# A change to a kernel

A Trainium2 kernel in Tile. Each change is traced through the code before it is run; then its result is given, and at the end why.

## The inputs

From the reference program:

~~~python
D_MODEL = 1024
BATCH = 1
SEQ = 512
DEPTH = 2
DEC_BATCH = 8
DEC_SEQ = 8
PAST_LEN = 4096
PAGE_SIZE = 128
N_AB_LAYERS = (DEPTH + 1) // 2
N_CD_LAYERS = DEPTH // 2
PLE_DIM = 256
D_FF = 4 * D_MODEL
CHUNK = 64
EPS = 1e-6
NEG = -1e30
A_HEADS = 4
A_DH = D_MODEL // (2 * A_HEADS)
A_W = A_HEADS * A_DH
CONV_W = 4
B_HEADS = 4
B_DH = D_MODEL // (2 * B_HEADS)
B_W = B_HEADS * B_DH
ROPE_BASE = 10000.0
C_HEADS = 4
C_DK = 128
C_DV = D_MODEL // (2 * C_HEADS)
C_KW = C_HEADS * C_DK
C_W = C_HEADS * C_DV
D_W = D_MODEL - C_W
D_GROUP = 16
D_GROUPS = D_W // D_GROUP
D_STATE = 64
AB_COLS = 4 * A_W + 2 * A_HEADS + 4 * B_W
CD_COLS = 2 * C_KW + 2 * C_W + D_W
kernel_name = 'hybrid_mlstm_retnet_hgrn2_s5_step'
_first_inputs = setup_inputs
_narrow_inputs = setup_inputs
~~~

The reference program's inputs, by name, type and shape:

~~~text
x_prompt: float32 [1, 512, 1024]
x_sample: float32 [8, 8, 1024]
state_mlstm_conv: float32 [1, 8, 3, 1024]
state_mlstm_C: float32 [1, 8, 4, 128, 128]
state_mlstm_n: float32 [1, 8, 4, 128]
state_mlstm_m: float32 [1, 8, 4]
state_ret: float32 [1, 8, 4, 128, 128]
state_hgrn: float32 [1, 8, 4, 128, 128]
state_s5_re: float32 [1, 8, 32, 64]
state_s5_im: float32 [1, 8, 32, 64]
p_prompt: float32 [2, 1, 512, 256]
p_sample: float32 [2, 8, 8, 256]
norm_mix: float32 [2, 1024]
norm_ff: float32 [2, 1024]
norm_ple: float32 [2, 1024]
norm_final: float32 [1024]
w_in_ab: float32 [1, 1024, 4104]
b_gate_ab: float32 [1, 8]
conv_w_ab: float32 [1, 4, 1024]
conv_b_ab: float32 [1, 1024]
gn_a: float32 [1, 512]
w_out_ab: float32 [1, 1024, 1024]
w_in_cd: float32 [1, 1024, 2560]
lb_logits: float32 [2, 512]
gn_c: float32 [1, 512]
s5_A_re: float32 [1, 32, 64]
s5_A_im: float32 [1, 32, 64]
s5_log_dt: float32 [1, 32]
s5_B_re: float32 [1, 32, 64, 16]
s5_B_im: float32 [1, 32, 64, 16]
s5_C_re: float32 [1, 32, 16, 64]
s5_C_im: float32 [1, 32, 16, 64]
s5_D: float32 [1, 512]
w_glu: float32 [1, 512, 512]
b_glu: float32 [1, 512]
w_out_cd: float32 [1, 1024, 1024]
w_ff1: float32 [2, 1024, 4096]
w_ff2: float32 [2, 4096, 1024]
w_ple_proj: float32 [2, 256, 1024]
w_ple_gate: float32 [2, 1024, 1024]
~~~

## The kernel

This version passes the check below. Parts that the changes do not touch are left out, as marked.

~~~python
import math
from contextlib import ExitStack, contextmanager
import numpy as np
import concourse.bass as bass
import concourse.tile as tile
from concourse import mybir
F32 = mybir.dt.float32
F32R = mybir.dt.float32r
AF = mybir.ActivationFunctionType
ALU = mybir.AluOpType
AX = mybir.AxisListType
PSUM = bass.MemoryType.PSUM
P = 128
NP = 512
NS = 64
NT = NP + NS
HALF = NT // 2
NB = 8
D = 1024
KD = 8
EPS = 1e-6
NEG = -1e30
ISQ = 128.0 ** -0.5
TT = [(0, 128), (128, 128), (256, 128), (384, 128), (512, 64)]
SEB, SGB, EB = 5,3,5
LOP = "fqig"
MAGIC = 12582912.0
def vec_layout():
    cols, n = {}, 0
    for name, w in (("mix0", 8), ("ff0", 8), ("ple0", 8), ("mix1", 8), ("ff1", 8), ("ple1", 8),
                    ("final", 8), ("gna", 4), ("cw", 32), ("cb", 8), ("gnc", 4), ("lb0", 4),
                    ("lb1", 4), ("bglu", 4)):
        cols[name] = (n, n + w)
        n += w
    return cols, n
VC, NV = vec_layout()
def c0_layout():
    cols, n = {}, 0
    for name, w in (("ident", 128), ("qmask", 128), ("vmask", 8), ("m01", NT), ("negp", 128), ("negs", 64),
                    ("sel", 512), ("cos", NT), ("sin", NT), ("rdec", 512), ("rdecs", 256),
                    ("rint", 512), ("rints", 256), ("rkd", 4), ("rkds", 4)):
        cols[name] = (n, n + w)
        n += w
    return cols, n
C0, NC0 = c0_layout()
NCC = C0["negp"][0]
NCA = C0["cos"][0]
def const0():
    c = np.zeros((P, NC0), np.float32)
    def put(name, a):
        lo, hi = C0[name]
        a = np.asarray(a, np.float32)
        c[:a.shape[0], lo:hi] = a.reshape(a.shape[0], -1)
    i = np.arange(P)
    put("ident", np.eye(P))
    put("negp", np.where(i[:, None] <= i[None, :], 0.0, NEG))
    s = np.arange(NS)
    same = (s[:, None] // 8 == s[None, :] // 8) & (s[:, None] <= s[None, :])
    put("negs", np.where(same, 0.0, NEG))
    qm = np.zeros((NB, NS), np.float32)
    qm[s // 8, s] = 1.0
    put("qmask", np.broadcast_to(qm[:4, :32].reshape(1, -1), (P, 128)))
    put("vmask", qm.T)
    sel = np.zeros((36, 4, P), np.float32)
    for h in range(4):
        sel[h, h] = 1.0
        sel[32 + h, h] = 1.0
    put("sel", sel)
    m = np.ones(NT, np.float32)
    m[0:NP:128] = 0.0
    m[NP::8] = 0.0
    put("m01", np.broadcast_to(m, (P, NT)))
    f = np.float32
    inv = (f(10000.0) ** (-np.arange(64, dtype=f) / f(64))).astype(f)
    pos = np.concatenate([np.arange(NP), 4096 + (np.arange(NS) % 8)]).astype(f)
    ang = (pos[None, :] * inv[:, None]).astype(f).astype(np.float64)
    co, si = np.cos(ang), np.sin(ang)
    put("cos", np.concatenate([co, co], 0))
    put("sin", np.concatenate([si, -si], 0))
    lg = np.log1p(-np.exp2(-5.0 - np.arange(4))).astype(np.float64)
    rel = i[None, :] - i[:, None]
    put("rdec", np.stack([np.where(rel >= 0, np.exp(np.maximum(rel, 0) * g), 0.0) * ISQ for g in lg], 1))
    rs = s[None, :] - s[:, None]
    put("rdecs", np.stack([np.where(same, np.exp(np.maximum(rs, 0) * g), 0.0) * ISQ for g in lg], 1))
    put("rint", np.broadcast_to(np.stack([np.exp((i + 1.0) * g) for g in lg])[None], (P, 4, P)))
    put("rints", np.broadcast_to(np.stack([np.exp((s % 8 + 1.0) * g) for g in lg])[None], (P, 4, NS)))
    put("rkd", np.stack([np.exp((127.0 - i) * g) * ISQ for g in lg], 1))
    put("rkds", np.stack([np.exp((7.0 - s % 8) * g) * ISQ for g in lg], 1))
    return c
def level_masks():
    i = np.arange(P)
    lev = []
    for b in (32, 16, 8, 4, 2, 1):
        m = (i[:, None] // (2 * b) == i[None, :] // (2 * b)) & (i[:, None] % (2 * b) < b)
        lev.append(m[:, i % (2 * b) >= b])
    lev.append(np.eye(P))
    return np.concatenate(lev, 1).astype(np.float32)
NLEV = 6 * 64 + P
RDEC = [(float(np.exp(128 * g)), float(np.exp(8 * g))) for g in np.log1p(-np.exp2(-5.0 - np.arange(4)))]
class Weights:
    def __init__(self):
        self.parts = []
    def add(self, *key):
        self.parts.append(key)
        return len(self.parts) - 1
AB = dict(q=0, k=512, v=1024, o=1536, i=2048, f=2052, rq=2056, rk=2568, rv=3080, rg=3592)
CD = dict(q=0, f=512, i=1024, g=1536, u=2048)
# ... lines 108 to 117 left out
        _, name, layer, c0, k0 = key
# ... lines 119 to 121 left out
        _, name, layer, c0, k0 = key
# ... lines 123 to 128 left out
        _, name, layer, c0, k0 = key
# ... lines 130 to 132 left out
class K:
    def __init__(self, ctx, tc, A, units):
        self.ctx, self.tc, self.nc, self.A, self.units = ctx, tc, tc.nc, A, units
        nc = self.nc
        e = ctx.enter_context
        self.cp = e(tc.tile_pool(name="cp", bufs=1))
        self.rp = e(tc.tile_pool(name="rp", bufs=1))
        self.xp = e(tc.tile_pool(name="xp", bufs=8))
        self.wp = e(tc.tile_pool(name="wp", bufs=2))
        self.np_ = e(tc.tile_pool(name="np", bufs=2))
        self.nn = 0
        self.vec = self.cp.tile([P, NV], F32, name="vec")
        nc.scalar.dma_start(self.vec, A["vec"])
        self.one = self.cp.tile([P, 1], F32, name="one")
        nc.vector.memset(self.one, 1.0)
        self.ones = self.cp.tile([P, P], F32R, name="ones")
        nc.vector.memset(self.ones.bitcast(F32), 1.0)
        self.eps = self.cp.tile([P, 1], F32, name="eps")
        nc.vector.memset(self.eps, EPS)
        nc.scalar.preload_act_table_set("natural_log_exp_and_others")
        self.cc = self.cp.tile([P, NCC], F32, name="cc")
        g = lambda n: self.cc[:, C0[n][0]:C0[n][1]]
        self.ident, self.qmask, self.vmask, self.m01 = g("ident"), g("qmask"), g("vmask")[:NS], g("m01")
        self.lb = self.cp.tile([P, 4], F32, name="lb")
        self.lbB = self.cp.tile([P, 4], F32, name="lbB")
        self.gnh = self.cp.tile([P, 4], F32, name="gnh")
        self.bh = self.cp.tile([P, 4], F32, name="bh")
        self.lev = self.cp.tile([P, NLEV], mybir.dt.uint8, name="lev")
        dp = e(tc.tile_pool(name="dp", bufs=1, space=bass.MemoryType.DRAM))
        dram = lambda n, w: [dp.tile([P, w], F32, name=f"{n}{i}") for i in range(4)]
        self.Ed, self.Gd, self.Td = dram("Ed", 1024), dram("Gd", 1152), dram("Td", 1024)
        self.sud, self.yd = dram("sud", NT), dram("yd", NT)
        self.prd = [dp.tile([P, NT], F32, name=f"prd{i}") for i in range(8)]
        self.Rd = dram("Rd", 3 * 512)
        self.PR = self.rp.tile([P, 32], F32, name="s5PR")
        self.PI = self.rp.tile([P, 32], F32, name="s5PI")
        self.h = [self.rp.tile([P, NT], F32, name=f"h{k}") for k in range(KD)]
    @contextmanager
    def psum(self, nb):
        with self.tc.tile_pool(name="pb", bufs=nb, space=PSUM) as self.pb:
            with self.tc.tile_pool(name="pm", bufs=8 - 2 * nb, space=PSUM) as self.pm:
                yield
    def v(self, name, j):
        return self.vec[:, VC[name][0] + j:VC[name][0] + j + 1]
    lo_pool = False
    def fetch(self, *key):
        i = self.units.add(*key)
        raw = self.wp.tile([P, 8 * P], F32, name=f"wr{i}", tag="wr")
        self.nc.sync.dma_start(raw, self.A["w"][i])
        return raw
    def parts(self, raw, pool=None):
        nc = self.nc
        pool = pool or self.wp
        hi = pool.tile([P, 8 * P], F32R, name="wh", tag="wh")
        lo = pool.tile([P, 8 * P], F32R, name="wl", tag="wl")
        nc.scalar.copy(hi, raw)
        (nc.gpsimd if self.lo_pool else nc.vector).tensor_tensor(lo, raw, hi.bitcast(F32), ALU.subtract)
        return hi.rearrange("p (k n) -> p k n", k=8), lo.rearrange("p (k n) -> p k n", k=8)
    def unit(self, *key, pool=None):
        return self.parts(self.fetch(*key), pool)
    def mm3(self, ps, wh, wl, xh, xl, first, last, halves=(0, 1), bank=None):
        mm = self.nc.tensor.matmul
        for a, b in ((wh, xh), (wh, xl), (wl, xh)):
            for j in halves:
                mm(ps[:, j if bank is None else bank, :HALF], a, b[:, j * HALF:(j + 1) * HALF],
                   start=first and a is wh and b is xh, stop=last and a is wl)
    def bulk(self):
        return self.pb.tile([P, 2, 512], F32, name="pb", tag="pb")
    def cols(self, w, xs, klist=range(8)):
        ps = self.bulk()
        ks = list(klist)
        for i, k in enumerate(ks):
            self.mm3(ps, w[0][:, k], w[1][:, k], xs[i][0], xs[i][1], i == 0, i == len(ks) - 1)
        return ps
    @staticmethod
    def pv(ps):
        return ps[:, :, :HALF]
    @staticmethod
    def sv(t):
        return t.rearrange("p (a b) -> p a b", a=2)
    def split(self, src, scale=None, pool=None):
        pool = pool or self.xp
        hi = pool.tile([P, NT], F32R, name="xh", tag="xh")
        lo = pool.tile([P, NT], F32R, name="xl", tag="xl")
        self.split_into(hi, lo, src, scale)
        return hi, lo
    def split_into(self, hi, lo, src, scale=None):
        nc = self.nc
        if scale is None:
            nc.scalar.copy(hi, src)
            nc.vector.tensor_tensor(lo, src, hi.bitcast(F32), ALU.subtract)
        else:
            nc.scalar.mul(hi, src, scale)
            nc.vector.scalar_tensor_tensor(lo, src, scale, hi.bitcast(F32), ALU.mult, ALU.subtract)
    def newton(self, r, m, t):
        nc = self.nc
        nc.vector.tensor_tensor(t, r, r, ALU.mult)
        nc.vector.scalar_tensor_tensor(t, t, -0.5, m, ALU.mult, ALU.mult)
        return nc.vector.scalar_tensor_tensor(r, t, 1.5, r, ALU.add, ALU.mult)
    def newton_sum(self, r, ps, t):
        nc = self.nc
        nc.vector.tensor_tensor(t, r, r, ALU.mult)
        nc.vector.scalar_tensor_tensor(t, t, -0.5 / D, ps, ALU.mult, ALU.mult)
        return nc.vector.scalar_tensor_tensor(r, t, 1.5, r, ALU.add, ALU.mult)
    def rsqrt(self, r, m, t):
        nc = self.nc
        I32 = mybir.dt.int32
        nc.vector.tensor_scalar(t.bitcast(I32), m.bitcast(I32), 1, None, ALU.logical_shift_right)
        nc.vector.tensor_scalar(r.bitcast(I32), t.bitcast(I32), -1.0, float(0x5f3759df), ALU.mult, ALU.add)
        for _ in range(3):
            ins = self.newton(r, m, t)
        return ins
    def norm(self, g, first=None, dve=False, tables=True):
        nc = self.nc
        xs = []
        r = self.np_.tile([P, NT], F32, name="r", tag="r", bufs=1)
        acc = [self.np_.tile([P, NT], F32, name="sqa", tag="sqa") for _ in range(2)]
        for k in range(KD):
# ... lines 251 to 254 left out
            else:
                t = self.np_.tile([P, NT], F32, name="sq", tag="sq")
# ... lines 257 to 259 left out
        def stat():
            if not done:
                done.append(1)
                if tables:
                    with self.tc.high_priority(400):
                        make()
                else:
                    make()
            return r
        def make():
            tt, stt = nc.vector.tensor_tensor, nc.vector.scalar_tensor_tensor
            hi, lo = (self.np_.tile([P, NT], F32R, name=f"sq{i}", tag="sq") for i in "hl")
# ... lines 272 to 288 left out
    def load(self):
        nc = self.nc
        with self.tc.tile_pool(name="lp", bufs=2) as lp:
# ... lines 292 to 301 left out
            for n2 in range(2):
                for n in range(4):
                    ps = self.cols(ws[n2], self.xple, (2 * n, 2 * n + 1))
                    o = lp.tile([P, NT], F32, name="po", tag="po", bufs=3)
# ... lines 306 to 310 left out
    def embed_in(self, l, pool, eng, xp=None):
        self.xple, ts = [], []
        for k in range(2):
            t = pool.tile([P, NT], F32, name="pin", tag="fu")
            eng.dma_start(t, self.A["pT"][l, k])
            ts.append(t)
        self.xple += [self.split(t, pool=xp or pool) for t in ts]
        return ts
    def finish(self, n0, gate, pt):
        nc = self.nc
        tt, stt = nc.vector.tensor_tensor, nc.vector.scalar_tensor_tensor
        ones = pt.tile([P, P], F32, name="ones", tag="ones", bufs=1)
        nc.vector.memset(ones, 1.0)
        acc = self.np_.tile([P, NT], F32, name="sqa", tag="sqa")
        for k in range(n0):
            if k == 0:
                nc.scalar.activation(acc, self.h[k], AF.Square)
            else:
                t = self.np_.tile([P, NT], F32, name="sq", tag="sq")
# ... lines 330 to 332 left out
        for j in range(2):
            s = slice(j * HALF, (j + 1) * HALF)
            pst = self.pmt()[:, :HALF]
            for n in range(n0, KD):
                last = gate(n, j)
                t = self.np_.tile([P, NT], F32, name="sq", tag="sq")[:, :HALF]
# ... lines 339 to 343 left out
            q, r = (pt.tile([P, HALF], F32, name=f"f{i}", tag=f"f{i}") for i in range(2))
# ... lines 345 to 352 left out
    def ff(self, l, hooks={}):
        nc = self.nc
        xs, r = self.norm(f"ff{l}")
        with self.tc.tile_pool(name=f"ff{l}", bufs=12) as up, self.tc.tile_pool(name=f"fa{l}", bufs=3) as ap:
            for b in range(4):
                us = []
                for n in range(8):
# ... lines 360 to 363 left out
                    u = ap.tile([P, NT], F32, name="fu", tag="fu")
                    nc.vector.scalar_tensor_tensor(self.sv(u), self.pv(ps), 0.0, self.sv(r()), ALU.max, ALU.mult)
                    nc.scalar.activation(u, u, AF.Square)
                    hi = up.tile([P, NT], F32R, name="uh", tag="uh")
                    lo = up.tile([P, NT], F32R, name="ul", tag="ul")
# ... lines 369 to 378 left out
    def ple(self, l, xq=None):
        nc = self.nc
        with self.tc.tile_pool(name=f"pl{l}", bufs=1) as pp, self.tc.tile_pool(name=f"pt{l}", bufs=2) as pt:
            prj = []
            if l == 0:
                for n in range(8):
                    o = pp.tile([P, NT], F32, name=f"prj{n}")
                    nc.sync.dma_start(o, self.prd[n])
                    prj.append(o)
            for n2 in range(2 if l else 0):
                w = self.unit("col2", "w_ple_proj", l, n2 * 512, 0)
                for n in range(4):
                    ps = self.cols(w, self.xple, (2 * n, 2 * n + 1))
                    o = pp.tile([P, NT], F32, name=f"prj{n2 * 4 + n}")
# ... lines 393 to 395 left out
            for n in range(8 if l == 0 else 4):
                w = self.unit("col", "w_ple_gate", l, n * P, 0)
                ps = self.cols(w, xs)
                z = pt.tile([P, NT], F32, name="z", tag="z")
# ... lines 400 to 405 left out
            with self.tc.tile_pool(name="wf", bufs=4) as wf:
                ws = [self.unit("col", "w_ple_gate", l, n * P, 0, pool=wf) for n in range(4, 8)]
                banks = {}
                def gate(n, j):
# ... lines 410 to 416 left out
                    z = pt.tile([P, NT], F32, name="z", tag="z")[:, :HALF]
# ... lines 418 to 423 left out
    def out_proj(self, name, k0, xs):
        nc = self.nc
        for n2 in range(4):
            w = self.unit("col4", name, 0, n2 * 256, k0)
            for n in range(2):
                ps = self.cols(w, xs, range(4 * n, 4 * n + 4))
                i = n2 * 2 + n
                nc.vector.tensor_tensor(self.sv(self.h[i]), self.sv(self.h[i]), self.pv(ps), ALU.add)
    def pmt(self):
        return self.pm.tile([P, 512], F32, name="pm", tag="pm")
    def transposes(self, src, n=P):
        nc = self.nc
        a, b = self.pmt(), self.pmt()
        for i, (t0, tn) in enumerate(TT):
            dst = a[:tn, i * n:(i + 1) * n] if i < 4 else b[:tn, :n]
            nc.tensor.transpose(dst, src[:n, t0:t0 + tn], self.ident[:n, :n])
        return a, b
    def gate_products(self, xs, mp):
        ps = self.cols(self.gate_w, xs)
        gv = mp.tile([4, 10], F32, name="gv")
        self.nc.scalar.dma_start(gv, self.A["gv"])
        return ps, gv
    def gate_rows(self, ps, r, gv, mp):
        nc = self.nc
        gi = mp.tile([4, NT], F32, name="gi")
        self.gR = mp.tile([P, NT], F32, name="gR")
        nc.gpsimd.memset(self.gR, 0.0)
        lf = self.gR[0:4]
        pv, rv = self.pv(ps), self.sv(r)
        nc.vector.tensor_tensor(self.sv(lf), pv[32:36], rv[32:36], ALU.mult)
        nc.vector.tensor_tensor(self.sv(gi), pv[0:4], rv[0:4], ALU.mult)
        return gi, lf, gv
    def gates(self, g, mq, mp):
        nc = self.nc
        gi, lf, gv = g
        e = mp.tile([4, NT], F32, name="ge")
# ... lines 460 to 466 left out
        b = mp.tile([4, NT], F32, name="gb")
        nc.vector.tensor_tensor_scan(b, self.m01[:4], lf, 0.0, ALU.mult, ALU.add)
        i2 = mp.tile([4, NT], F32, name="gi2")
# ... lines 470 to 475 left out
        m = mp.tile([4, NT], F32, name="gm")
        nc.vector.tensor_tensor_scan(m, lf, i2, 0.0, ALU.add, ALU.max)
        mo = mp.tile([4, 9], F32, name="gmo")
# ... lines 479 to 481 left out
        mprev = mp.tile([4, 4], F32, name="gmp")
# ... lines 483 to 486 left out
        R = self.gR
        X = mq.tile([36, 2, NT], F32R, name="gX")
# ... lines 489 to 491 left out
        cs = lambda t: t[:, NP:].rearrange("p (c t) -> p c t", c=8)
        tt(cp(R[32:36]), cp(R[0:4]), cp(al)[:, :, 127:128].to_broadcast([4, 4, 128]), ALU.add)
        tt(cs(R[32:36]), cs(R[0:4]), cs(al)[:, :, 7:8].to_broadcast([4, 8, 8]), ALU.add)
        ts(R[64:68], m, -1.0, None, ALU.mult)
        x1 = e
        tt(cp(x1), cp(al), mprev.unsqueeze(2).to_broadcast([4, 4, 128]), ALU.add)
        tt(cs(x1), cs(al), m0.unsqueeze(2).to_broadcast([4, 8, 8]), ALU.add)
        for j, t in enumerate((al, x1)):
            nc.vector.tensor_copy(X[0:4, j], t)
            tt(X[32:36, j], t, X[0:4, j].bitcast(F32), ALU.subtract)
        cols = mq.tile([P, 5, 12], F32, name="gcols")
        ps = self.pmt()
        for i, (t0, tn) in enumerate(TT):
            nc.tensor.transpose(ps[:tn, i * 68:(i + 1) * 68], R[:68, t0:t0 + tn], self.ident[:68, :68])
        pp = ps[:, :340].rearrange("p (i c) -> p i c", i=5)
        for a, n in ((slice(0, 4), P), (slice(4, 5), NS)):
            nc.vector.tensor_copy(cols[:n, a, 0:4], pp[:n, a, 0:4])
            nc.scalar.activation(cols[:n, a, 4:8], pp[:n, a, 32:36], AF.Exp)
# ... lines 510 to 512 left out
    def conv(self, ps, r, j, hp):
        nc = self.nc
        ext = hp.tile([P, NP + 3 + 88], F32, name="ext", tag="ext")
        pe = ext[:, :NP + 3]
        se = ext[:, NP + 3:].rearrange("p (b t) -> p b t", b=NB)
        nc.gpsimd.memset(pe[:, :3], 0.0)
        nc.gpsimd.tensor_copy(se[:, :, :3], self.cst[:, j])
        tt = nc.vector.tensor_tensor
        tt(pe[:, 3:3 + HALF], ps[:, 0, :HALF], r[:, :HALF], ALU.mult)
        tt(pe[:, 3 + HALF:], ps[:, 1, :NP - HALF], r[:, HALF:NP], ALU.mult)
        tt(se[:, :, 3:], ps[:, 1, NP - HALF:HALF].rearrange("p (b t) -> p b t", b=NB),
           r[:, NP:].rearrange("p (b t) -> p b t", b=NB), ALU.mult)
        nc.gpsimd.tensor_copy(self.cop[:, j], pe[:, NP:NP + 3])
        nc.gpsimd.tensor_copy(self.cos_[:, j], se[:, :, 8:11])
        acc = hp.tile([P, NT], F32, name="acc", tag="acc", bufs=4)
        for o, i in ((acc[:, :NP], lambda q: pe[:, q:q + NP]),
                     (acc[:, NP:].rearrange("p (b t) -> p b t", b=NB), lambda q: se[:, :, q:q + 8])):
            nc.vector.tensor_scalar(o, i(0), self.v("cw", 4 * j), self.v("cb", j), ALU.mult, ALU.add)
            for q in range(1, 4):
                nc.vector.scalar_tensor_tensor(o, i(q), self.v("cw", 4 * j + q), o, ALU.mult, ALU.add)
        sg = hp.tile([P, NT], F32, name="sg", tag="sg")
# ... lines 534 to 536 left out
    def c(self, name):
        lo, hi = C0[name]
        if hi <= NCA:
            return self.c0[:, lo - NCC:hi - NCC]
        return self.c0b[:, lo - NCA:hi - NCA]
    def mlstm_in(self, h, xs, r, hp):
# ... lines 543 to 546 left out
        ps = self.cols(self.unit("col", "w_in_ab", 0, AB["v"] + h * P, 0), xs)
        vT = hp.tile([P, NT], F32, name="vT", tag="vT")
        tt(self.sv(vT), self.pv(ps), self.sv(r), ALU.mult)
        ps = self.cols(self.unit("col", "w_in_ab", 0, AB["o"] + h * P, 0), xs)
        oT = hp.tile([P, NT], F32, name="oT", tag="oT", bufs=2)
# ... lines 552 to 554 left out
    def mlstm(self, h, ins, cols, X, hp):
# ... lines 556 to 558 left out
        V = hp.tile([P, 5, 132], F32, name="V", tag="V", bufs=2)
        nc.gpsimd.memset(V[:, :, 128:129], 1.0)
        self.evac_tm(V, self.transposes(vT))
        O = hp.tile([P, 5, P], F32, name="O", tag="O")
        po = self.transposes(oT)
        ts(O[:, 0:4], po[0].rearrange("p (a b) -> p a b", a=4), 1.0, None, ALU.add)
        ts(O[:NS, 4], po[1][:NS, :P], 1.0, None, ALU.add)
        Kt = hp.tile([P, 5, P], F32, name="Kt", tag="Kt", bufs=2)
        pk = self.transposes(kT)
        for i, (t0, tn) in enumerate(TT):
            src = pk[0][:, i * P:(i + 1) * P] if i < 4 else pk[1][:tn, :P]
            nc.scalar.mul(Kt[:tn, i], src, cols[:tn, i, 4 + h:5 + h])
        sel = self.sel[:, h]
        W = hp.tile([P, NT], F32, name="W", tag="W", bufs=2)
        wi = hp.tile([P, NT], F32, name="wi", tag="wi")
        pa, px, pz = self.pmt(), self.pmt(), self.pmt()
        nc.tensor.matmul(pa, sel, X[:, 0, :NP], start=True, stop=True)
        nc.tensor.matmul(px, sel, X[:, 1, :NP], start=True, stop=True)
        nc.tensor.matmul(pz[:, 0:NS], sel, X[:, 0, NP:], start=True, stop=True)
        nc.tensor.matmul(pz[:, NS:2 * NS], sel, X[:, 1, NP:], start=True, stop=True)
        c4 = lambda t: t.rearrange("p (c t) -> p c t", c=4)
        tt(c4(W[:, :NP]), c4(pa), self.c("negp").unsqueeze(1).to_broadcast([P, 4, P]), ALU.add)
        tt(W[:NS, NP:], pz[:NS, :NS], self.c("negs")[:NS], ALU.add)
        nc.scalar.activation(wi[:, :NP], px, AF.Exp)
        nc.scalar.activation(wi[:, NP:], pz[:, NS:2 * NS], AF.Exp)
        for i, (t0, tn) in enumerate(TT):
            nc.scalar.activation(W[:tn, t0:t0 + tn], W[:tn, t0:t0 + tn], AF.Exp, bias=cols[:tn, i, h:h + 1])
        pa, pz = self.pmt(), self.pmt()
        for i, (t0, tn) in enumerate(TT):
            dst = pa[:, t0:t0 + tn] if i < 4 else pz[:tn, :tn]
            nc.tensor.matmul(dst, kT[:, t0:t0 + tn], qT[:, t0:t0 + tn], start=True, stop=True)
        stt(W[:, :NP], pa, 0.25 * ISQ, W[:, :NP], ALU.mult, ALU.mult)
        stt(W[:NS, NP:], pz[:NS, :NS], 0.25 * ISQ, W[:NS, NP:], ALU.mult, ALU.mult)
        qi = hp.tile([P, NT], F32, name="qi", tag="qi", bufs=2)
        stt(qi, qT, 0.5, wi, ALU.mult, ALU.mult)
        Cs = hp.tile([P, 4, 129], F32, name="Cs", tag="Cs")
        for c in range(4):
            if c % 2 == 0:
                pu = self.pmt().rearrange("p (a b) -> p a b", a=2)
            nc.tensor.matmul(pu[:, c % 2, :129], Kt[:, c], V[:, c, :129], start=True, stop=True)
            if c == 0:
                nc.scalar.copy(Cs[:, 0], pu[:, 0, :129])
# ... lines 601 to 605 left out
        hs = hp.tile([P, 5, P], F32, name="hs", tag="hs")
        st = hp.tile([P, 4, 5], F32, name="st", tag="st")
        dd, rd, ss = st[:, 0], st[:, 1], st[:, 2]
        nc.gpsimd.memset(st, 1.0)
        for i, (t0, tn) in enumerate(TT):
            if i % 2 == 0:
                po = self.pmt().rearrange("p (a b) -> p a b", a=2)
            o = po[:tn, i % 2, :129]
            nc.tensor.matmul(o, W[:tn, t0:t0 + tn], V[:tn, i, :129], start=True, stop=i == 0)
            if 0 < i < 4:
                nc.tensor.matmul(o, qi[:, t0:t0 + tn], Cs[:, i - 1], start=False, stop=True)
            if i == 4:
                self.sample_state(o, qd, C0s)
# ... lines 619 to 623 left out
            stt(hs[:tn, i], po[:tn, i % 2, :128], rd[:tn, i:i + 1], O[:tn, i], ALU.mult, ALU.mult)
        self.state_out("Cs", h, 129, C0s, Kt, V, wi[:, NP + 7::8], hp)
        self.head_out(hs, st, hp, self.v("gna", h), None)
    def evac_tm(self, dst, ps):
        nc = self.nc
        nc.scalar.copy(dst[:, 0:4, :P], ps[0].rearrange("p (a b) -> p a b", a=4))
        nc.scalar.copy(dst[:NS, 4, :P], ps[1][:NS, :P])
    def state_in(self, name, h, n):
        t = self.sp.tile([P, NB, n], F32, name="s_in", tag="s_in")
        self.nc.sync.dma_start(t, self.A[name][h])
        return t
    def state_out(self, name, h, n, C, Kt, V, dec, hp):
        nc = self.nc
        Cn = C
        if dec is not None and not isinstance(dec, float):
            nc.gpsimd.tensor_tensor(Cn, C, dec.unsqueeze(2).to_broadcast([P, NB, n]), ALU.mult)
        for b0, b1 in ((0, 3), (3, 6), (6, 8)):
            ps = self.pmt()[:, :(b1 - b0) * n]
            Vm = hp.tile([NS, 3, n], F32, name="Vm", tag="Vm", bufs=2)[:, :b1 - b0]
            nc.gpsimd.tensor_tensor(Vm, V[:NS, 4, :n].unsqueeze(1).to_broadcast([NS, b1 - b0, n]),
                                    self.vmask[:, b0:b1].unsqueeze(2).to_broadcast([NS, b1 - b0, n]), ALU.mult)
            nc.tensor.matmul(ps, Kt[:NS, 4], Vm.rearrange("p b n -> p (b n)"), start=True, stop=True)
            o = Cn[:, b0:b1].rearrange("p b n -> p (b n)")
            if isinstance(dec, float):
                nc.vector.scalar_tensor_tensor(o, C[:, b0:b1].rearrange("p b n -> p (b n)"), dec, ps, ALU.mult, ALU.add)
            else:
                nc.vector.tensor_tensor(o, o, ps, ALU.add)
        nc.sync.dma_start(self.A[name][h], Cn)
    def qdiag(self, q, hp, tag="qd"):
        qd = hp.tile([P, 2, 4, 32], F32, name="qd", tag=tag, bufs=1)
        self.nc.gpsimd.tensor_tensor(qd, q[:, NP:].rearrange("p (g t) -> p g t", g=2).unsqueeze(2).to_broadcast([P, 2, 4, 32]),
                                     self.qmask.rearrange("p (b t) -> p b t", b=4).unsqueeze(1).to_broadcast([P, 2, 4, 32]),
                                     ALU.mult)
        return qd
    def sample_state(self, o, qd, S0):
        for b in range(4):
            for g in range(2):
                self.nc.tensor.matmul(o[32 * g:32 * g + 32], qd[:, g, b], S0[:, 4 * g + b], start=False, stop=b == 3)
    def head_out(self, hs, st, hp, scale, gate):
# ... lines 663 to 665 left out
        for i, (t0, tn) in enumerate(TT):
            sq = hp.tile([P, P], F32, name="hsq", tag="hsq")
            nc.scalar.activation(sq[:tn], hs[:tn, i], AF.Square, accum_out=ss[:tn, i:i + 1])
        nc.vector.tensor_scalar(m, ss, 1.0 / 128, EPS, ALU.mult, ALU.add)
        self.rsqrt(rr, m, t)
        for n, a in ((P, slice(0, 4)), (NS, slice(4, 5))):
            nc.vector.tensor_tensor(hs[:n, a], hs[:n, a], rr[:n, a].unsqueeze(2).to_broadcast([n, a.stop - a.start, P]), ALU.mult)
        pa, pz = self.pmt(), self.pmt()
        for i, (t0, tn) in enumerate(TT):
            dst = pa[:, t0:t0 + tn] if i < 4 else pz[:, :tn]
            nc.tensor.transpose(dst, hs[:tn, i], self.ident[:tn, :tn])
        o = self.mo.tile([P, NT], F32, name="mo", tag="mo")
        for s, src in ((slice(0, NP), pa), (slice(NP, NT), pz[:, :NS])):
            if gate is None:
                nc.vector.tensor_scalar(o[:, s], src, scale, None, ALU.mult)
            else:
                nc.vector.scalar_tensor_tensor(o[:, s], src, scale, gate[:, s], ALU.mult, ALU.mult)
        self.mixed.append(o)
    def rope(self, ps, hp, tag):
        nc = self.nc
        o = hp.tile([P, NT], F32, name=tag, tag="acc", bufs=4)
        t = hp.tile([P, NT], F32, name="rt", tag="O")
        pv = self.pv(ps)
        nc.vector.tensor_tensor(self.sv(o), pv, self.sv(self.cosr), ALU.mult)
        for a, b in ((0, 64), (64, 0)):
            nc.vector.tensor_tensor(self.sv(t)[a:a + 64], pv[b:b + 64], self.sv(self.sinr)[b:b + 64], ALU.mult)
        nc.gpsimd.tensor_tensor(o, o, t, ALU.add)
        return o
    def retention(self, h, xs, r, hp):
# ... lines 695 to 698 left out
        ps = self.cols(self.unit("col", "w_in_ab", 0, AB["rv"] + h * P, 0), xs)
        vT = hp.tile([P, NT], F32, name="vT", tag="vT")
        tt(self.sv(vT), self.pv(ps), self.sv(r), ALU.mult)
        ps = self.cols(self.unit("col", "w_in_ab", 0, AB["rg"] + h * P, 0), xs)
        gT = hp.tile([P, NT], F32, name="oT", tag="oT", bufs=2)
        sg = hp.tile([P, NT], F32, name="sg", tag="sg")
# ... lines 705 to 707 left out
        V = hp.tile([P, 5, 132], F32, name="V", tag="V", bufs=2)
        self.evac_tm(V, self.transposes(vT))
        Kt = hp.tile([P, 5, P], F32, name="Kt", tag="Kt", bufs=2)
        pk = self.transposes(kT)
        nc.scalar.mul(Kt[:, 0:4], pk[0].rearrange("p (c d) -> p c d", c=4), self.c("rkd")[:, h:h + 1])
        nc.scalar.mul(Kt[:NS, 4], pk[1][:NS, :P], self.c("rkds")[:NS, h:h + 1])
        W = hp.tile([P, NT], F32, name="W", tag="W", bufs=2)
        pa, pz = self.pmt(), self.pmt()
        for i, (t0, tn) in enumerate(TT):
            dst = pa[:, t0:t0 + tn] if i < 4 else pz[:tn, :tn]
            nc.tensor.matmul(dst, kT[:, t0:t0 + tn], qT[:, t0:t0 + tn], start=True, stop=True)
        c4 = lambda t: t.rearrange("p (c t) -> p c t", c=4)
        tt(c4(W[:, :NP]), c4(pa), self.c("rdec")[:, h * P:(h + 1) * P].unsqueeze(1).to_broadcast([P, 4, P]), ALU.mult)
        tt(W[:NS, NP:], pz[:NS, :NS], self.c("rdecs")[:NS, h * NS:(h + 1) * NS], ALU.mult)
        qi = hp.tile([P, NT], F32, name="qi", tag="qi", bufs=2)
        nc.gpsimd.tensor_tensor(c4(qi[:, :NP]), c4(qT[:, :NP]),
                                self.c("rint")[:, h * P:(h + 1) * P].unsqueeze(1).to_broadcast([P, 4, P]), ALU.mult)
        nc.gpsimd.tensor_tensor(qi[:, NP:], qT[:, NP:], self.c("rints")[:, h * NS:(h + 1) * NS], ALU.mult)
        S = hp.tile([P, 4, P], F32, name="Cs", tag="Cs")
        pu = self.pmt().rearrange("p (a b) -> p a b", a=4)
        for c in range(4):
            nc.tensor.matmul(pu[:, c], Kt[:, c], V[:, c, :P], start=True, stop=True)
        nc.scalar.copy(S[:, 0], pu[:, 0])
        for c in range(1, 4):
# ... lines 732 to 735 left out
        hs = hp.tile([P, 5, P], F32, name="hs", tag="hs")
        st = hp.tile([P, 4, 5], F32, name="st", tag="st")
        nc.gpsimd.memset(st, 1.0)
        self.attend(W, V, qi, S, qd, S0, hs)
        self.state_out("rs", h, P, S0, Kt, V, RDEC[h][1], hp)
        self.head_out(hs, st, hp, 0.5, gT)
    def attend(self, W, V, qi, S, qd, S0, hs):
        nc = self.nc
        po, pz = self.pmt(), self.pmt()
        for i, (t0, tn) in enumerate(TT):
            o = po[:, t0:t0 + tn] if i < 4 else pz[:tn, :P]
            nc.tensor.matmul(o, W[:tn, t0:t0 + tn], V[:tn, i, :P], start=True, stop=i == 0)
            if 0 < i < 4:
                nc.tensor.matmul(o, qi[:, t0:t0 + tn], S[:, i - 1], start=False, stop=True)
            if i == 4:
                self.sample_state(o, qd, S0)
        nc.scalar.copy(hs[:, 0:4], po.rearrange("p (a b) -> p a b", a=4))
        nc.scalar.copy(hs[:NS, 4], pz[:NS, :P])
    def mix0(self):
        nc, tc = self.nc, self.tc
        with ExitStack() as st:
            mp = st.enter_context(tc.tile_pool(name="m0", bufs=1))
            self.mo = st.enter_context(tc.tile_pool(name="mo0", bufs=8))
            self.c0 = mp.tile([P, NCA - NCC], F32, name="c0")
            self.sel = mp.tile([36, 4, P], F32R, name="sel")
            self.cst = mp.tile([P, 8, NB, 3], F32, name="cst")
            self.cop = mp.tile([P, 8, 3], F32, name="cop")
            self.cos_ = mp.tile([P, 8, NB, 3], F32, name="cos_")
            self.mixed = []
            xs, r = self.norm("mix0", dve=True, tables=False)
            inner = st.enter_context(ExitStack())
            hp = inner.enter_context(tc.tile_pool(name="h0", bufs=1))
            self.sp = inner.enter_context(tc.tile_pool(name="s0", bufs=2))
            with tc.tile_pool(name="g0", bufs=1) as gp:
# ... lines 770 to 777 left out
            for h in range(4):
# ... lines 779 to 781 left out
                if h == 1:
                    self.c0b = inner.enter_context(tc.tile_pool(name="cb", bufs=1)).tile([P, NC0 - NCA], F32, name="c0b")
# ... lines 784 to 793 left out
            xo = st.enter_context(tc.tile_pool(name="xo0", bufs=4))
            self.out_proj("w_out_ab", 4, [self.split(o, pool=xo) for o in self.mixed[4:]])
    def tiny(self, name, n=32):
        return self.tp.tile([P, n], F32, name=name)
    def pexp(self, o, x):
# ... lines 799 to 810 left out
        i = self.tp.tile([P, 32], mybir.dt.int32, name="pe_i")
        nc.vector.tensor_copy(i, n)
        stt(o, t, 1.0, i.bitcast(F32), ALU.add, ALU.mult)
    def cmul(self, orr, oi, ar, ai, br, bi, t):
        tt = self.nc.vector.tensor_tensor
        tt(orr, ar, br, ALU.mult)
        tt(t, ai, bi, ALU.mult)
        tt(orr, orr, t, ALU.subtract)
        tt(oi, ar, bi, ALU.mult)
        tt(t, ai, br, ALU.mult)
        tt(oi, oi, t, ALU.add)
    def s5_tables(self, sp):
# ... lines 823 to 825 left out
        s5a = sp.tile([P, 96], F32, name="s5a")
# ... lines 827 to 840 left out
        pr, pi = sp.tile([P, 9, 32], F32, name="s5pr"), sp.tile([P, 9, 32], F32, name="s5pi")
# ... lines 842 to 866 left out
        tb = sp.tile([P, 8, 32], F32, name="s5tb")
        def powers(r_, i_, base):
            for m in (1, 2, 4):
                lo, hi = base + m, base + 2 * m
                br = r_[:, base + m - 1:base + m].to_broadcast([P, m, 32])
                bi = i_[:, base + m - 1:base + m].to_broadcast([P, m, 32])
                self.cmul(r_[:, lo:hi], i_[:, lo:hi], r_[:, base:lo], i_[:, base:lo], br, bi, tb[:, :m])
                yield
        yield from powers(pr, pi, 1)
        PR, PI = self.PR, self.PI
# ... lines 877 to 879 left out
        W1, W2 = sp.tile([P, 9, 32], F32, name="s5w1"), sp.tile([P, 9, 32], F32, name="s5w2")
# ... lines 881 to 885 left out
        Y1, Y2 = sp.tile([P, 8, 32], F32, name="s5y1"), sp.tile([P, 8, 32], F32, name="s5y2")
        yr, yi = sp.tile([P, 8, 32], F32, name="s5yr"), sp.tile([P, 8, 32], F32, name="s5yi")
# ... lines 888 to 897 left out
    def unit_length(self, c, s, q, t):
        nc = self.nc
        tt = nc.vector.tensor_tensor
        tt(q, c, c, ALU.mult)
        tt(t, s, s, ALU.mult)
        tt(q, q, t, ALU.add)
        nc.vector.tensor_scalar(q, q, -0.5, 1.5, ALU.mult, ALU.add)
        tt(c, c, q, ALU.mult)
        tt(s, s, q, ALU.mult)
    def s5_phases(self, sp, mag, co, si):
        nc = self.nc
        tt = nc.vector.tensor_tensor
        self.m8 = sp.tile([P, 32], F32, name="s5m8")
# ... lines 911 to 922 left out
    def s5_turn(self, sp, ct):
# ... lines 924 to 926 left out
        R = sp.tile([P, 2, 8, 64], F32, name="s5R", tag="s5t")
        M = sp.tile([P, 8, 64], F32, name="s5M", tag="s5E")
        C, S = R[:, 0], R[:, 1]
# ... lines 930 to 944 left out
    def s5_hooks(self, st):
        nc = self.nc
        sp = st.enter_context(self.tc.tile_pool(name="s5k", bufs=1))
        W = {}
        def tables():
            self.sD = sp.tile([16, 32], F32, name="s5D")
            nc.sync.dma_start(self.sD, self.A["s5D"])
            lev = sp.tile([P, NLEV], F32, name="levf", tag="s5t")
            nc.sync.dma_start(lev, self.A["lev"])
            nc.gpsimd.tensor_copy(self.lev, lev)
            self.zer = sp.tile([16, 4, 112], F32, name="s5zero")
            nc.gpsimd.memset(self.zer, 0.0)
            self.bounds(sp)
            yield
            W["t"] = yield from self.s5_tables(sp)
        pieces = tables()
        def piece(n=2):
            for _ in range(n):
                next(pieces, None)
        def elem(ct):
            W1, W2, Y1, Y2 = W["t"]
            gs = slice(8 * ct, 8 * ct + 8)
            G = sp.tile([P, 8, 9, 16], F32, name="s5G", tag="s5G")
            ET = sp.tile([P, 8, 8, 16], F32, name="s5ET", tag="s5ET")
            t = sp.tile([P, 8, 9, 16], F32, name="s5t", tag="s5t")
            tt = nc.vector.tensor_tensor
            for o, m, T1, T2, q in ((ET, 8, Y1, Y2, 0), (G, 9, W1, W2, 1)):
                bc = sp.tile([P, 2, 8, 16], F32, name="s5bc", tag="s5bc")
# ... lines 973 to 980 left out
        def prod(ct, q):
            G, ET = W[ct]
            gs = slice(8 * ct + 4 * q, 8 * ct + 4 * q + 4)
            E = sp.tile([P, 4, P], F32, name="s5E", tag="s5E")
            KT = sp.tile([16, 4, P], F32, name="s5KT", tag="s5KT")
# ... lines 986 to 997 left out
            dg = sp.tile([16, 4, 16], F32, name="s5dg", tag="s5dg")
# ... lines 999 to 1021 left out
    def s5_in(self, xs, rf, sp):
        nc = self.nc
        self.ya = []
        self.Z = sp.tile([P, 32, 73], F32, name="s5Z")
        self.U = sp.tile([P, 32, 72], F32, name="s5U")
        self.smp = sp.tile([P, 32, 8], F32, name="s5smp")
        nc.sync.dma_start(self.Z[:, :, 0:8], self.A["s5x"].rearrange("p (g b) -> p g b", b=8))
        nc.gpsimd.memset(self.Z[:, :, 8:9], 0.0)
        for ct in range(4):
# ... lines 1031 to 1034 left out
            su = sp.tile([P, 8, 72], F32, name="su", tag="su", bufs=2)
# ... lines 1036 to 1044 left out
    def s5_state(self, sp):
# ... lines 1046 to 1048 left out
        for ct in range(4):
            R = [sp.tile([P, 512], F32, name="sR", tag="sE", bufs=SEB) for _ in range(3)]
            for j, a in enumerate(R):
                nc.sync.dma_start(a, self.Rd[ct][:, 512 * j:512 * j + 512])
            C, S, M = R
            for q in range(2):
                E = sp.tile([P, 4, P], F32, name="sE", tag="sE", bufs=SEB)
# ... lines 1056 to 1064 left out
            w, t = (sp.tile([P, 512], F32, name=f"s5w{i}", tag="su", bufs=2) for i in range(2))
# ... lines 1066 to 1074 left out
        tmp = sp.tile([P, 2, 256], F32, name="s5tmp", tag="su", bufs=2)
# ... lines 1076 to 1085 left out
        fin = sp.tile([P, 32], F32, name="s5fin")
        nc.gpsimd.tensor_copy(fin, Z[:, :, 72])
        nc.sync.dma_start(self.A["s5p"], fin)
    def s5_out(self, sp, cts):
        nc = self.nc
        Z, U = self.Z, self.U
        for ct in cts:
            yd = self.yd[ct].rearrange("(g h) (i c) -> h i g c", h=16, i=8)
            Y = sp.tile([P, 8, 72], F32, name="sY", tag="su", bufs=2)
            for q in range(2):
                G = sp.tile([P, 4, 9, 16], F32, name="sG", tag="sG", bufs=SGB)
                T = sp.tile([P, 4, P], F32, name="sT", tag="sE", bufs=SEB)
# ... lines 1098 to 1110 left out
            t = sp.tile([P, NT], F32, name="gt", tag="su", bufs=2)
# ... lines 1112 to 1117 left out
    def s5_glu(self, sp, hp):
# ... lines 1119 to 1121 left out
        for n2 in range(2):
            w = self.unit("glu", n2 * 256)
            for n in range(2):
                i = 2 * n2 + n
                ps = self.cols(w, xs, range(4 * n, 4 * n + 4))
                t = sp.tile([P, NT], F32, name="gt", tag="su", bufs=2)
                nc.scalar.activation(self.sv(t), self.pv(ps), AF.Tanh, bias=self.bh[:, i:i + 1], scale=0.5)
                s = sp.tile([P, NT], F32, name="gs", tag="su", bufs=2)
# ... lines 1130 to 1134 left out
    def hgrn(self, h, xs, r, hp):
        nc = self.nc
        tt, ts, stt = nc.vector.tensor_tensor, nc.vector.tensor_scalar, nc.vector.scalar_tensor_tensor
        tile_ = lambda name, bufs=1: hp.tile([P, NT], F32, name=name, tag=name, bufs=bufs)
        def col(s):
            self.lo_pool = s in LOP
            w = self.unit("col", "w_in_cd", 0, CD[s] + h * P, 0)
            self.lo_pool = False
            return self.cols(w, xs)
        ps = col("f")
        z, k = tile_("z"), tile_("k")
        uw = hp.tile([P, 2, NT], F32, name="uw", tag="uw")
# ... lines 1147 to 1163 left out
        ps = col("q")
        q = tile_("q", 2)
        stt(self.sv(q), self.pv(ps), ISQ, self.sv(r), ALU.mult, ALU.mult)
        ps = col("i")
        vT = tile_("z")
        tt(self.sv(vT), self.pv(ps), self.sv(r), ALU.mult)
        ps = col("g")
# ... lines 1171 to 1174 left out
        V = hp.tile([P, 5, P], F32, name="V", tag="V", bufs=2)
# ... lines 1176 to 1178 left out
        dec = hp.tile([P, 12], F32, name="dec", tag="dec")
# ... lines 1180 to 1189 left out
        Kt = hp.tile([P, 5, P], F32, name="Kt", tag="Kt")
        self.evac_tm(Kt, self.transposes(kl))
        W = hp.tile([P, 640], F32, name="W", tag="W")[:, :NT]
# ... lines 1193 to 1229 left out
        S = hp.tile([P, 4, P], F32, name="Cs", tag="Cs")
# ... lines 1231 to 1239 left out
        hs = hp.tile([P, 5, P], F32, name="hs", tag="W")
        st = hp.tile([P, 4, 5], F32, name="st", tag="st")
# ... lines 1242 to 1245 left out
    def bounds(self, mp):
# ... lines 1247 to 1250 left out
        d = mp.tile([P, 32], F32, name="lbd")
        e = mp.tile([P, 32], F32, name="lbe")
        t = mp.tile([P, 4], F32, name="lbt")
# ... lines 1254 to 1266 left out
    def mix1(self):
        nc, tc = self.nc, self.tc
        with ExitStack() as st:
            mp = st.enter_context(tc.tile_pool(name="m1", bufs=1))
            self.mo = st.enter_context(tc.tile_pool(name="mo1", bufs=4))
# ... lines 1272 to 1274 left out
            sp = inner.enter_context(tc.tile_pool(name="s5", bufs=1))
            hp = inner.enter_context(tc.tile_pool(name="h1", bufs=1))
            self.sp = inner.enter_context(tc.tile_pool(name="s1", bufs=1))
# ... lines 1278 to 1290 left out
            xo = st.enter_context(tc.tile_pool(name="xo1", bufs=4))
            self.out_proj("w_out_cd", 0, [self.split(o, pool=xo) for o in self.mixed])
def build(tc, A, units):
    with ExitStack() as ctx:
# ... lines 1295 to 1299 left out
        with k.psum(3):
            with tc.tile_pool(name="xq", bufs=4) as xq:
# ... lines 1302 to 1308 left out
def feat(a):
    a = np.asarray(a)
    return np.ascontiguousarray(a.reshape(a.shape[0], -1, P).transpose(1, 2, 0))
def host_arrays(w):
    w = {n: np.asarray(a) for n, a in w.items()}
    vec = np.zeros((P, NV), np.float32)
    def put(name, a):
        lo, hi = VC[name]
        vec[:, lo:hi] = a
# ... lines 1318 to 1339 left out
    C = np.concatenate([w["state_mlstm_C"][0], w["state_mlstm_n"][0][..., None]], -1)
# ... lines 1341 to 1344 left out
    two = lambda a: np.concatenate([a, a], 0)
# ... lines 1346 to 1355 left out
OUTS = {"yT": (8, P, NT), "m": (4, 9), "cop": (P, 8, 3), "cos": (P, 8, NB, 3), "Cp": (4, P, 129), "Cs": (4, P, NB, 129),
        "hgp": (4, P, P), "hgs": (4, P, NB, P), "s5p": (P, 32), "s5s": (P, 256), "rp": (4, P, P), "rs": (4, P, NB, P)}
NU = 219
def kernel(**inputs):
# ... lines 1360 to 1364 left out
    A = {}
    for n, a in arrays.items():
        A[n[3:-5]] = nc.dram_tensor(n, a.shape, mybir.dt.from_np(a.dtype), kind="ExternalInput").ap()
    A["w"] = nc.dram_tensor("in_w_dram", (NU, P, 8 * P), F32, kind="ExternalInput").ap()
    for n, shape in OUTS.items():
        A[n] = nc.dram_tensor(f"out_{n}_dram", shape, F32, kind="ExternalOutput").ap()
# ... lines 1371 to 1388 left out
    return tuple(np.ascontiguousarray(a) for a in out)
~~~

## The check

Each version is built for the chip and then run in the instruction-level simulator with its race detector on. The run must end, and the outputs must be finite and agree with the reference within bounds. A version can fail by a data race, a semaphore race, a deadlock, NaN or inf, wrong values, a read of memory that it has not written, or a refusal by the build. The simulator fills memory that was never written with NaN and refuses most reads of bytes that still belong to an earlier tile. Tile gives a tile its slot at its first write; tiles of one tag take their slots in the order in which the code first writes them, while other ready work may be reordered; a deadlock over slots is found when the kernel is built.

## Change 1, to the kernel above

~~~diff
--- before.py
+++ after.py
@@ -36,7 +36,7 @@
 VC, NV = vec_layout()
 def c0_layout():
     cols, n = {}, 0
-    for name, w in (("ident", 128), ("qmask", 128), ("vmask", 8), ("m01", NT), ("negp", 128), ("negs", 64),
+    for name, w in (("ident", 128), ("qmask", 128), ("vmask", 4), ("m01", NT), ("negp", 128), ("negs", 64),
                     ("sel", 512), ("cos", NT), ("sin", NT), ("rdec", 512), ("rdecs", 256),
                     ("rint", 512), ("rints", 256), ("rkd", 4), ("rkds", 4)):
         cols[name] = (n, n + w)
@@ -60,7 +60,7 @@
     qm = np.zeros((NB, NS), np.float32)
     qm[s // 8, s] = 1.0
     put("qmask", np.broadcast_to(qm[:4, :32].reshape(1, -1), (P, 128)))
-    put("vmask", qm.T)
+    put("vmask", qm[:4].T + qm[4:].T)
     sel = np.zeros((36, 4, P), np.float32)
     for h in range(4):
         sel[h, h] = 1.0
@@ -634,21 +634,29 @@
         return t
     def state_out(self, name, h, n, C, Kt, V, dec, hp):
         nc = self.nc
-        Cn = C
-        if dec is not None and not isinstance(dec, float):
-            nc.gpsimd.tensor_tensor(Cn, C, dec.unsqueeze(2).to_broadcast([P, NB, n]), ALU.mult)
-        for b0, b1 in ((0, 3), (3, 6), (6, 8)):
-            ps = self.pmt()[:, :(b1 - b0) * n]
-            Vm = hp.tile([NS, 3, n], F32, name="Vm", tag="Vm", bufs=2)[:, :b1 - b0]
-            nc.gpsimd.tensor_tensor(Vm, V[:NS, 4, :n].unsqueeze(1).to_broadcast([NS, b1 - b0, n]),
-                                    self.vmask[:, b0:b1].unsqueeze(2).to_broadcast([NS, b1 - b0, n]), ALU.mult)
-            nc.tensor.matmul(ps, Kt[:NS, 4], Vm.rearrange("p b n -> p (b n)"), start=True, stop=True)
-            o = Cn[:, b0:b1].rearrange("p b n -> p (b n)")
+        if not isinstance(dec, float):
+            nc.gpsimd.tensor_tensor(C, C, dec.unsqueeze(2).to_broadcast([P, NB, n]), ALU.mult)
+        def add(o, ps):
             if isinstance(dec, float):
-                nc.vector.scalar_tensor_tensor(o, C[:, b0:b1].rearrange("p b n -> p (b n)"), dec, ps, ALU.mult, ALU.add)
+                nc.vector.scalar_tensor_tensor(o, o, dec, ps, ALU.mult, ALU.add)
             else:
                 nc.vector.tensor_tensor(o, o, ps, ALU.add)
-        nc.sync.dma_start(self.A[name][h], Cn)
+        Vm = hp.tile([NS, 4, P], F32, name="Vm", tag="Vm", bufs=2)
+        nc.gpsimd.tensor_tensor(Vm, V[:NS, 4, :P].unsqueeze(1).to_broadcast([NS, 4, P]),
+                                self.vmask.unsqueeze(2).to_broadcast([NS, 4, P]), ALU.mult)
+        ps = [self.pmt() for _ in range(2)]
+        rows = [slice(32 * g, 32 * g + 32) for g in range(2)]
+        for g in range(2):
+            nc.tensor.matmul(ps[g], Kt[rows[g], 4], Vm[rows[g]].rearrange("p b n -> p (b n)"), start=True, stop=True)
+        if n > P:
+            pn = self.pmt()[:, :8]
+            for g in range(2):
+                nc.tensor.matmul(pn[:, 4 * g:4 * g + 4], Kt[rows[g], 4], self.vmask[rows[g]], start=True, stop=True)
+        for g in range(2):
+            add(C[:, 4 * g:4 * g + 4, :P], ps[g].rearrange("p (b n) -> p b n", b=4))
+        if n > P:
+            add(C[:, :, P], pn)
+        nc.sync.dma_start(self.A[name][h], C)
     def qdiag(self, q, hp, tag="qd"):
         qd = hp.tile([P, 2, 4, 32], F32, name="qd", tag=tag, bufs=1)
         self.nc.gpsimd.tensor_tensor(qd, q[:, NP:].rearrange("p (g t) -> p g t", g=2).unsqueeze(2).to_broadcast([P, 2, 4, 32]),
~~~

### Trace

1. The hunks, in order.
- Hunk 1: `vmask` width goes from 8 to 4 in `c0_layout`. Every later column of `C0` moves left by 4, and so do `NCC`, `NCA` and `NC0`.
- Hunk 2: the host table `vmask` becomes `qm[:4].T + qm[4:].T`, shape [64, 4].
- Hunk 3a: the alias `Cn` and the `dec is not None` test go. A helper `add` holds the two VectorE forms.
- Hunk 3b: `Vm` (tag "Vm", bufs=2) becomes [64, 4, 128], written by one GpSimd instruction.
- Hunk 3c: two `pm` tiles `ps[0]`, `ps[1]`, each written by a matmul with 32 contraction rows, at partitions 0..31 and 32..63.
- Hunk 3d: for `n > P`, a third `pm` tile `pn` [128, 8], written by two matmuls from those same two row ranges.
- Hunk 3e: the adds into `C` and the DMA out.

2. Hunk 1, layout. `ident` is 0..128, `qmask` 128..256, `vmask` 256..260, `m01` 260..836, so `NCC` = 836 (it was 840). `cc` is sized by `NCC`, and `g` slices by `C0`. `c0` is sized `NCA - NCC` and `c0b` `NC0 - NCA`; both differences are unchanged, and `c()` subtracts the same constants. The DMA that fills `cc` is in lines left out. The printed lines hold no literal offset into this table.

3. Hunk 2, mask values. `qm[s // 8, s] = 1`, so the new `vmask[s, j]` is 1 where `(s // 8) % 4 == j`. Row 0 gives j = 0 (batch 0), row 31 gives j = 3 (batch 3), row 32 gives j = 0 (batch 4), row 63 gives j = 3 (batch 7). `put` writes `c[:64, 256:260]`, shape [64, 4] on both sides. The only printed readers of `self.vmask` are in the new `state_out`.

4. Hunk 3a. Could `dec` be None, now that the test is gone? `mlstm` passes `wi[:, NP + 7::8]`, and `retention` passes `RDEC[h][1]`, a float. The call in `hgrn`, if any, is left out. `Cn` was `C`, so `stt(o, o, dec, ps)` reads the same bytes as the old form.

5. Hunk 3b. `Vm[s, j, :] = V[s, 4, :128] * vmask[s, j]`. `V[:NS, 4, :P]` is written by `evac_tm` through `dst[:NS, 4, :P]`. Both inputs are SBUF from partition 0, which is legal for GpSimd. Size is 4 × 128 × 4 = 2048 bytes per partition, against 3 × 129 × 4 = 1548 before, so two buffers grow by about 1 KiB. The SBUF total cannot be formed, since pools are partly left out. One `Vm` per call alternates over two slots and is released after its two matmuls.

6. Hunk 3c, values and banks.
- g = 0: `Kt[0:32, 4]` [32, 128] against `Vm[0:32]` [32, 512]. Column block j is the sum over rows of batch j, and it goes to `C[:, 0:4, :P]`.
- g = 1: rows 32..63, block j is batch 4 + j, and it goes to `C[:, 4:8, :P]`.
- 512 fp32 columns fill one 2 KiB bank exactly.
- Both operands of each matmul start at the same partition, 0 or 32.

The Trainium skill, "TensorE: Matmul & The Clock Gate", states that the row of the tile position follows the start partition of the operands, and that matmuls in distinct row groups run concurrently, a few nanoseconds apart. These two matmuls are therefore row tiles (0, 0) and (32, 0). Do they share a bank? No: `ps = [self.pmt() for _ in range(2)]` gives each its own tile, and both tiles are live until the adds.

7. Hunk 3d, values. With n = 129 (`state_out("Cs", h, 129, ...)`), the old column 128 of `V` was the memset 1.0, so the old column was `Kt.T @ mask`. The new `pn[:, 4g + j]` is the sum of `Kt` rows of batch 4g + j, which is the same quantity. `add(C[:, :, P], pn)` has shape [128, 8] on both sides, a step of 129 elements in `C`, and one PSUM input. `C[:, :, 128]` was already scaled by the GpSimd multiply over all n columns. The second `start=True` clears written-bits over the bank but not data, and nothing accumulates afterwards, so columns 0..3 keep their values. The arithmetic is right.

8. Hunk 3d, the bank. `pn = self.pmt()[:, :8]` is a single tile, one bank.
- g = 0: `matmul(pn[:, 0:4], Kt[0:32, 4], vmask[0:32])`, row tile 0, output on partitions 0..127.
- g = 1: `matmul(pn[:, 4:8], Kt[32:64, 4], vmask[32:64])`, row tile 32, output on partitions 0..127.

Both write all four quadrants of the same bank, back to back on TensorE. Does anything hold the second until the first has completed? Their columns are disjoint, `Kt` and `vmask` are ready for both, and no other engine touches `pn` between them. Tile gives two TensorE instructions on one bank queue order only, and that order is not sufficient across row tiles. The Trainium skill, "PSUM — Partial Sum Buffer", states that different row tiles must not access one bank at the same time, that software has to synchronise them, and that two such writes raised the collision error at 4 or more fp32 columns per matmul. Each matmul here writes 4 columns. In-order start and completion does not exclude overlap in time. The result is an unordered pair of writes to one bank × quadrant, in every mLSTM head.

9. A similar shape for contrast: `sample_state` writes `o[32 * g:32 * g + 32]` of one bank, but its operands `qd[:, g, b]` span all 128 rows. Those are column tiles on different quadrants, which is a different case from step 8.

10. Slots. `pm` has `8 - 2 * nb` buffers; the printed `k.psum(3)` gives 2, and the value around `mix0` is left out. `mlstm` writes `pa, px, pz` and releases each by a read that needs no further slot. In `state_out`, `pn` is written before the adds in code order. With 2 slots, `pn` waits for the release of `ps[0]`, which needs only `add` for g = 0, and that add depends on the first matmul and the GpSimd scaling, not on `pn`. No cycle forms. The reuse of a freed bank waits on the VectorE read, which orders `pn` behind the earlier matmuls but does not order its own two writes.

11. Removed waits. The old loop ordered three `Vm` writes over two slots and three adds ahead of the DMA. The new DMA reads all of `C` and so depends on all three adds. For n = 128 (`retention`) the `pn` branch is skipped, and `C[:, 4g:4g+4, :P]` covers every column.

12. Weighing. Layout, mask, values, operand legality and slots close on printed lines. SBUF growth of about 1 KiB is an unquantified build risk, and a build-time check on the row-tile pattern is not shown by any printed line. The fault that follows from the code is step 8: two row tiles write the bank of `pn` with no wait between them, first at mLSTM head 0, independent of scheduling. The forecast is a PSUM bank conflict reported as a data race.

Verdict before the run: it fails with a data race (chance of passing: 17 in 100).

### Result

The version failed with a data race.

~~~text
PsumBankConflict: PSUM bank conflict (core 0): PE WRITE(pm_919) and the earlier PE WRITE(pm_919) both use PSUM bank 6, partitions 0-31, and nothing orders them: the earlier instruction is PE instruction #462 and engine PE is only synchronized with PE instructions through #449. PSUM collision: two Tensor Engine matmuls from different row tiles (stationary operands at SBUF partitions 0 and 32, tiling mode 32x128) write the same PSUM bank quadrant (partitions 0-127 and 0-127) without ordering. The PE array runs different row tiles of one tiling mode concurrently; on trn2 this is NRT error 1004 (PSUM_COLLISION) at 4 or more fp32 columns per matmul and silently wrong sums at 1-2 columns.
Prior Instruction I-920 :  PE Matmult wait:S[DVE_49]>=139 out=[dt.float32@pm_919_set:[[512, 128], [1, 4]]] in=[dt.float32@cc_79_set+256:[[836, 32], [1, 4]], dt.float32@Kt_807_set+512:[[640, 32], [1, 128]]] start_tensor_calc=True stop_tensor_calc=True tile_size=(32, 128) tile_position=(0, 0) 
Current Instruction I-921 :  PE Matmult out=[dt.float32@pm_919_set+4:[[512, 128], [1, 4]]] in=[dt.float32@cc_79_set+27008:[[836, 32], [1, 4]], dt.float32@Kt_807_set+20992:[[640, 32], [1, 128]]] start_tensor_calc=True stop_tensor_calc=True tile_size=(32, 128) tile_position=(32, 0)  update:S[PE_49]+=2
~~~

## Trying a fix

Step 8 found it. pm_919 is `pn`, bank 6: I-920 at tile position (0, 0) writes its columns 0..3 and I-921 at (32, 0) writes columns 4..7. PE is synchronized only through #449, while the earlier write is #462. Each row tile needs its own PSUM tile.

~~~diff
--- before.py
+++ after.py
@@ -649,12 +649,10 @@
         for g in range(2):
             nc.tensor.matmul(ps[g], Kt[rows[g], 4], Vm[rows[g]].rearrange("p b n -> p (b n)"), start=True, stop=True)
-        if n > P:
-            pn = self.pmt()[:, :8]
-            for g in range(2):
-                nc.tensor.matmul(pn[:, 4 * g:4 * g + 4], Kt[rows[g], 4], self.vmask[rows[g]], start=True, stop=True)
         for g in range(2):
             add(C[:, 4 * g:4 * g + 4, :P], ps[g].rearrange("p (b n) -> p b n", b=4))
-        if n > P:
-            add(C[:, :, P], pn)
+            if n > P:
+                pn = self.pmt()[:, :4]
+                nc.tensor.matmul(pn, Kt[rows[g], 4], self.vmask[rows[g]], start=True, stop=True)
+                add(C[:, 4 * g:4 * g + 4, P], pn)
         nc.sync.dma_start(self.A[name][h], C)
     def qdiag(self, q, hp, tag="qd"):
~~~

Each `pn` now holds one row tile's output. Any reuse of its bank waits for the VectorE add, which waits for the matmul. An mLSTM call uses four `pm` tiles instead of three, but each `pn` follows the add that frees `ps[g]`, so two slots suffice. The two four-column adds cover the same eight columns. The earlier build reached simulation, so space and call arguments held; a hidden fault in later heads is the remaining, small risk. Chance of passing: 91 in 100.

The patched version passed the check.

The pass confirms that separate tiles for the two row tiles remove the reported conflict and that the slots suffice; it was not run on a chip. The patch cures the fault and keeps the four-block `Vm` and the row-split matmuls. It gives up writing `pn` ahead of both adds, and uses two four-column adds for one of eight. "Each row tile needs its own PSUM tile" is too strict: an ordering wait between the writes would also do. No printed line shows another place to mend.

## Why change 1 failed

Step 8 has the deciding rule, from the Trainium skill, "PSUM — Partial Sum Buffer": different row tiles may not use one bank at once. A run on a chip would meet the fault too: 4 columns per matmul raise the collision error, and 1 or 2 give silently wrong sums. Before the change, `matmul(ps, Kt[:NS, 4], Vm...)` contracted all 64 rows from partition 0 in one instruction per `pm` tile, so no two row tiles existed to share a bank.

The trace in hindsight. Step 8 decided it, and steps 5 to 7 hold with it: the patched version keeps the same `Vm`, the same `ps[g]` matmuls and the same sums for the last column.

Steps 2, 4 and 10 rested partly on left-out lines: the `cc` fill, the `hgrn` call and the `pm` count around `mix0`. The first run settles the build doubts of step 12, since the version was built and reached the simulator, so neither SBUF space nor a slot cycle stopped it. A `dec` of None, the doubt of step 4, would have failed at `dec.unsqueeze(2)` during that build. The message does not name the head, so "first at mLSTM head 0" is likely only.

To carry over. When a matmul is split by operand start partition (0, 32, ...), check every destination: give each row tile its own PSUM tile, or order the writes by a wait, because disjoint columns of one bank in the same 32-partition quadrant still collide.
